# A change to a kernel

A Trainium2 kernel in Tile. Each change is traced through the code before it is run; then its result is given, and at the end why.

## The inputs

From the reference program:

~~~python
D_MODEL = 2048
BATCH = 1
SEQ = 256
DEPTH = 2
DEC_BATCH = 8
DEC_SEQ = 1
PAST_LEN = 2048
PAGE_SIZE = 128
N_MIXERS = 2
N_CONV_LAYERS = (DEPTH + 1) // N_MIXERS
N_HGRN_LAYERS = DEPTH // N_MIXERS
D_CONV = D_MODEL
CONV_WIDTH = 31
HGRN_EXPAND = 128
HGRN_HEADS = D_MODEL // HGRN_EXPAND
HGRN_DK = HGRN_EXPAND
HGRN_DV = D_MODEL // HGRN_HEADS
CHUNK = 64
D_FF = 5632
FFN_WIDTH = 3
EPS = 1e-6
kernel_name = "hybrid_conformer_hgrn2_convffn_step"
_drawn_inputs = setup_inputs
def setup_inputs(seed: int = 0) -> dict:
    key = jax.random.key(seed)
    ks = jax.random.split(key, 32)
    def nrm(k, shape, scale):
        return jax.random.normal(k, shape, dtype=jnp.float32) * scale
    D = D_MODEL
    return {
        'x_prompt': nrm(ks[0], (BATCH, SEQ, D), 1.0),
        'x_sample': nrm(ks[1], (DEC_BATCH, DEC_SEQ, D), 1.0),
        'state_conv': nrm(ks[2], (N_CONV_LAYERS, DEC_BATCH, CONV_WIDTH - 1, D_CONV), 0.5),
        'state_hgrn': nrm(ks[3], (N_HGRN_LAYERS, DEC_BATCH, HGRN_HEADS, HGRN_DK, HGRN_DV), 0.3),
        'state_ffn': nrm(ks[4], (DEPTH, DEC_BATCH, FFN_WIDTH - 1, 2 * D_FF), 1.0),
        'norm_mix': 1.0 + nrm(ks[5], (DEPTH, D), 0.02),
        'norm_ffn': 1.0 + nrm(ks[6], (DEPTH, D), 0.02),
        'norm_final': 1.0 + nrm(ks[7], (D,), 0.02),
        'conv_w_pw1': nrm(ks[8], (N_CONV_LAYERS, D, 2 * D_CONV), D ** -0.5),
        'conv_b_pw1': nrm(ks[9], (N_CONV_LAYERS, 2 * D_CONV), 0.02),
        'conv_w_dw': nrm(ks[10], (N_CONV_LAYERS, CONV_WIDTH, D_CONV), CONV_WIDTH ** -0.5),
        'conv_b_dw': nrm(ks[11], (N_CONV_LAYERS, D_CONV), 0.02),
        'conv_ln_g': 1.0 + nrm(ks[12], (N_CONV_LAYERS, D_CONV), 0.02),
        'conv_ln_b': nrm(ks[13], (N_CONV_LAYERS, D_CONV), 0.02),
        'conv_w_pw2': nrm(ks[14], (N_CONV_LAYERS, D_CONV, D), D_CONV ** -0.5),
        'conv_b_pw2': nrm(ks[15], (N_CONV_LAYERS, D), 0.02),
        'hgrn_w_q': nrm(ks[16], (N_HGRN_LAYERS, D, HGRN_HEADS * HGRN_DK), D ** -0.5),
        'hgrn_w_f': nrm(ks[17], (N_HGRN_LAYERS, D, HGRN_HEADS * HGRN_DK), D ** -0.5),
        'hgrn_w_i': nrm(ks[18], (N_HGRN_LAYERS, D, HGRN_HEADS * HGRN_DV), D ** -0.5),
        'hgrn_w_g': nrm(ks[19], (N_HGRN_LAYERS, D, D), D ** -0.5),
        'hgrn_w_o': nrm(ks[20], (N_HGRN_LAYERS, D, D), D ** -0.5),
        'hgrn_lb_raw': nrm(ks[21], (N_HGRN_LAYERS, HGRN_HEADS * HGRN_DK), 1.0),
        'hgrn_norm_g': 1.0 + nrm(ks[22], (N_HGRN_LAYERS, D), 0.02),
        'ffn_w_up': nrm(ks[23], (DEPTH, D, 2 * D_FF), D ** -0.5),
        'ffn_w_dw': nrm(ks[24], (DEPTH, FFN_WIDTH, 2 * D_FF), FFN_WIDTH ** -0.5),
        'ffn_b_dw': nrm(ks[25], (DEPTH, 2 * D_FF), 0.02),
        'ffn_w_down': nrm(ks[26], (DEPTH, D_FF, D), D_FF ** -0.5),
    }
def setup_inputs(seed=0):
    import zlib
    import numpy as np
    out = dict(_drawn_inputs(seed))
    spreads = {}
    factors = {'norm_final': 7.904,
     'conv_ln_g': 3.535,
     'conv_ln_b': 3.67,
     'hgrn_norm_g': 22.235,
     'ffn_b_dw': 2.981,
     'norm_ffn': 2.761,
     'conv_b_pw2': 4.614}
    for name, (base, spread) in spreads.items():
        noise = np.random.default_rng([zlib.crc32(name.encode()), seed]).standard_normal(out[name].shape)
        drawn = base * np.exp(spread * noise) if base else spread * noise
        out[name] = __import__('jax').numpy.asarray(drawn.astype(out[name].dtype))
    for name, factor in factors.items():
        out[name] = (out[name] * factor).astype(out[name].dtype)
    return out
~~~

## The kernel

This version passes the check below. Parts that the changes do not touch are left out, as marked.

~~~python
from contextlib import ExitStack
from itertools import zip_longest
import concourse.bass as bass
import concourse.tile as tile
from concourse import mybir
from concourse._compat import with_exitstack
F32 = mybir.dt.float32
F32R = mybir.dt.float32r
I32 = mybir.dt.int32
AF = mybir.ActivationFunctionType
ALU = mybir.AluOpType
AX = mybir.AxisListType
PSUM = bass.MemoryType.PSUM
DRAM = bass.MemoryType.DRAM
P = 128
D = 2048
KT = D // P
SEQ = 256
NB = 8
T = SEQ + NB
CW = 31
HEADS = 16
DFF = 5632
FT = DFF // P
CHUNKS = 4
FC = FT // CHUNKS
EPS = 1e-6
LV = [0, 1, 2, 4, 8, 16, 32]
_FIELDS = [
    ("norm_mix", 2 * KT), ("lb_raw", KT), ("b_pw1", 2 * KT), ("b_dw", KT), ("ln_g", KT), ("ln_b", KT), ("b_pw2", KT),
    ("norm_ffn", 2 * KT), ("norm_final", KT), ("hgrn_g", KT), ("w_dw", KT * CW),
    ("ffn_w", 2 * 2 * FT * 3), ("ffn_b", 2 * 2 * FT),
]
COL, NPAR = {}, 0
# ... lines 35 to 44 stand in the diff
HGRN, _g = [], 0
for _h in range(HEADS):
    HGRN += [("hf", _h), ("hq", _h), ("hi", _h)]
    if _h in GATE_AFTER:
        HGRN.append(("hg", _g))
        _g += 1
HGRN += [("hg", _h) for _h in range(_g, HEADS)]
# ... lines 52 to 63 stand in the diff
    x = [xall[:, k, :] for k in range(KT)]
    par = cp.tile([P, NPAR], F32, tag="par", name="par")
    cst = cp.tile([P, P + len(LV) * 64], F32, tag="cst", name="cst")
    ones = cp.tile([P, P], F32, tag="ones", name="ones")
    vec.memset(ones, 1.0)
    near = COL["w_dw"]
    nc.sync.dma_start(par[:, :near], a["par"][:, :near])
    ident = cst[:, :P]
    def pcol(name, i):
        c = COL[name] + i
        return par[:, c : c + 1]
    order = []
    for i in range(KT):
        order += [("pw1", i), ("pw1", KT + i)]
    order += [("pw2", i) for i in range(KT)]
    def ffn_order(layer):
        ups = [[(f"up{layer}", j) for f in range(c * FC, c * FC + FC) for j in (f, FT + f)] for c in range(CHUNKS)]
        dns = [[(f"dn{layer}", c * KT + n) for n in range(KT)] for c in range(CHUNKS)]
        seq = ups[0]
        for c in range(1, CHUNKS):
            seq = seq + ups[c] + dns[c - 1]
        return seq + dns[-1]
    order += ffn_order(0)
    order += HGRN
    order += [("ho", i) for i in range(KT)]
    order += ffn_order(1)
    raw, parts = {}, {}
    cnt = dict(load=0, hi=0, lo=0, use=0)
    def depth(key):
        return FC if key[0].startswith("dn") else KT
    def load(between=None):
        if cnt["load"] < len(order):
            key = order[cnt["load"]]
            w = wp.tile([P, KT, P], F32, tag="w", name=f"w_{key[0]}_{key[1]}")
# ... lines 98 to 106 left out
    def split_hi():
        if cnt["hi"] < len(order):
            key = order[cnt["hi"]]
            cnt["hi"] += 1
            if key in NATIVE:
                parts[key] = (raw.pop(key), None)
                return
            kk = depth(key)
            wh = wp.tile([P, KT, P], F32R, tag="wh", name=f"wh_{key[0]}_{key[1]}")
            act.copy(wh[:, :kk, :], raw[key][:, :kk, :])
            parts[key] = (wh, None)
    def split_lo():
        if cnt["lo"] < len(order):
            key = order[cnt["lo"]]
            cnt["lo"] += 1
            if key in NATIVE:
                return
            kk = depth(key)
            wl = wp.tile([P, KT, P], F32R, tag="wl", name=f"wl_{key[0]}_{key[1]}")
            wh = parts[key][0]
            vec.tensor_tensor(out=wl[:, :kk, :], in0=raw.pop(key)[:, :kk, :], in1=wh.bitcast(F32)[:, :kk, :], op=ALU.subtract)
            parts[key] = (wh, wl)
    def upto(what, fn, i):
        while cnt[what] < min(i, len(order)):
            fn()
    todo = [([], [], []) for _ in range(12)]
    def later(slots, fn, last=False, first=False):
        todo[slots][0 if first else 2 if last else 1].append(fn)
    def turn():
        todo.append(([], [], []))
        return todo.pop(0)
    def flush():
        for _ in range(len(todo)):
# ... lines 140 to 142 left out
    def step(pt, ww, k, last, rhs, full):
        wh, wl = ww
        if wl is None:
            pe.matmul(pt[:, :T], wh[:, k, :], full[k], start=(k == 0), stop=last)
# ... lines 147 to 150 left out
        pe.matmul(pt[:, :T], wl[:, k, :], rh, start=False, stop=last)
    def slot(keys, rhs, full=None, ahead=AHEAD):
        upto("hi", split_hi, cnt["use"] + len(keys))
        upto("lo", split_lo, cnt["use"] + len(keys))
        pts = []
        for key in keys:
            assert order[cnt["use"]] == key, (order[cnt["use"]], key)
            cnt["use"] += 1
            pts.append((bank(f"p_{key[0]}_{key[1]}"), parts.pop(key)))
        upto("load", load, cnt["use"] - 1 + LOADS)
        for k in range(depth(keys[0])):
            for pt, ww in pts:
                step(pt, ww, k, k == depth(keys[0]) - 1, rhs, full)
        begin, early, late = turn()
        for fn in begin:
            fn()
        upto("hi", split_hi, cnt["use"] + ahead)
        for fn in early:
            fn()
        upto("lo", split_lo, cnt["use"] + ahead)
        for fn in late:
            fn()
        return [pt for pt, _ in pts]
    def rsqrt_steps(y, v, t):
        yi = y.bitcast(I32)
        yield vec.tensor_scalar(out=yi, in0=v.bitcast(I32), scalar1=1, scalar2=None, op0=ALU.arith_shift_right)
        yield vec.tensor_scalar(out=yi, in0=yi, scalar1=-1.0, scalar2=float(0x5F3759DF), op0=ALU.mult, op1=ALU.add)
        for _ in range(3):
# ... lines 179 to 182 left out
        for _ in rsqrt_steps(y, v, t):
            pass
    class Stats:
# ... lines 186 to 188 left out
        def square(self, src):
            sq = sp.tile([P, T], F32, tag="sq", name=f"sq_{self.name}_{self.n}", bufs=3)
            act.activation(sq, src, AF.Square)
            return sq
        def add(self, sq):
            self.last = sq
            if self.n == KT - 1 and self.apart:
                return
            if self.n == 0:
                self.acc = sp.tile([P, T], F32, tag="acc", name=f"acc_{self.name}")
                self.first = sq
            else:
                vec.tensor_tensor(out=self.acc, in0=self.first if self.n == 1 else self.acc, in1=sq, op=ALU.add)
            self.n += 1
        def finish(self, pt=None):
            if pt is None:
                pt = ps.tile([P, 512], F32, tag="st", name=f"st_{self.name}", bufs=1)
                pe.matmul(pt[:, :T], ones, self.acc, start=True, stop=True)
            v = sp.tile([P, T], F32, tag="nv", name=f"nv_{self.name}")
            t = sp.tile([P, T], F32, tag="nt", name=f"nt_{self.name}")
            vec.tensor_scalar(out=v, in0=pt[:, :T], scalar1=1.0 / D, scalar2=EPS, op0=ALU.mult, op1=ALU.add)
            rsqrt(self.y, v, t)
    def high(k, src, name, scale=None, h=None):
        if h is None:
            h = sp.tile([P, T], F32R, tag=f"h{k}", name=f"h_{name}_{k}")
        if scale is None:
            act.copy(h, src)
        else:
            act.activation(h, src, AF.Identity, scale=scale)
        return h
    def low(k, src, h, name, scale=None, lo=None):
        if lo is None:
            lo = sp.tile([P, T], F32R, tag=f"l{k}", name=f"l_{name}_{k}")
        if scale is None:
            vec.tensor_tensor(out=lo, in0=src, in1=h.bitcast(F32), op=ALU.subtract)
        else:
            vec.scalar_tensor_tensor(out=lo, in0=src, scalar=scale, in1=h.bitcast(F32), op0=ALU.mult, op1=ALU.subtract)
        return h, lo
    def residual(n, pt, st, hl, name, scale, bias=None):
        hold = {}
        def add():
            if bias is None:
                vec.tensor_tensor(out=x[n], in0=x[n], in1=pt[:, :T], op=ALU.add)
            else:
                vec.scalar_tensor_tensor(out=x[n], in0=pt[:, :T], scalar=bias, in1=x[n], op0=ALU.add, op1=ALU.add)
            if st is not None:
                hold["sq"] = st.square(x[n])
            if hl is not None:
                hl.append(high(n, x[n], name, scale(n)))
            elif st is not None:
                act.activation(x[n], x[n], AF.Identity, scale=pcol("norm_final", n))
        def rest():
            if hl is not None:
                hl[n] = low(n, x[n], hl[n], name, scale(n))
            if st is not None:
                st.add(hold["sq"])
        later(0, add)
        later(0, rest, last=True)
    lb = cp.tile([P, KT], F32, tag="lb", name="lb")
    lbc = cp.tile([P, KT], F32, tag="lbc", name="lbc")
    def lower_bounds():
        r = par[:, COL["lb_raw"] : COL["lb_raw"] + KT].unsqueeze(2)
        e = cp.tile([P, KT, 1], F32, tag="e", name="e")
        vec.tensor_reduce(out=lb, in_=r, axis=AX.X, op=ALU.max)
        vec.tensor_tensor(out=e, in0=r, in1=lb.unsqueeze(2), op=ALU.subtract)
        act.activation(e, e, AF.Exp)
        vec.tensor_reduce(out=lb, in_=e, axis=AX.X, op=ALU.add)
        vec.reciprocal(lb, lb)
        vec.tensor_tensor(out=e, in0=e, in1=lb.unsqueeze(2), op=ALU.mult)
        vec.tensor_tensor(out=lb, in0=e[:, :, 0], in1=e[:, :, 0], op=ALU.subtract)
        vec.tensor_scalar(out=lbc, in0=lb, scalar1=-1.0, scalar2=1.0, op0=ALU.mult, op1=ALU.add)
    with ExitStack() as ph:
        gp = ph.enter_context(tc.tile_pool(name="gp", bufs=1))
        cstate = gp.tile([P, KT, CW - 1, NB], F32, tag="cstate", name="cstate")
        lower_bounds()
        load(lambda k: nc.sync.dma_start(xall[:, k : k + 4, :], a["x"][:, k : k + 4, :]))
        upto("load", load, 2)
        nc.sync.dma_start(par[:, near:], a["par"][:, near:])
        upto("load", load, 3)
        nc.sync.dma_start(cstate, a["cs"])
        st = Stats("mix0")
        xr = []
        for k in range(KT):
            sq = st.square(x[k])
            t = sp.tile([P, T], F32, tag=f"h{k}", name=f"xr{k}")
            vec.tensor_scalar(out=t, in0=x[k], scalar1=pcol("norm_mix", k), scalar2=None, op0=ALU.mult)
            st.add(sq)
            xr.append(t)
        csum = gp.tile([P, KT, NB], F32, tag="csum", name="csum")
        ulast = gp.tile([P, KT, CW - 1 + NB], F32, tag="ulast", name="ulast")
        wall = par[:, COL["w_dw"] : COL["w_dw"] + KT * CW].rearrange("p (k j) -> p k j", j=CW)
        def conv_state():
            vec.tensor_tensor(out=cstate, in0=cstate, in1=wall[:, :, : CW - 1].unsqueeze(3).to_broadcast((P, KT, CW - 1, NB)),
                              op=ALU.mult)
# ... lines 283 to 288 stand in the diff
        def summed(i):
            sq = m.pop(("sq", i))
            if i == 0:
                m["d"] = gp.tile([P, T], F32, tag="dsum", name="dsum")
                m["q"] = gp.tile([P, T], F32, tag="qsum", name="qsum")
                vec.tensor_copy(m["d"], c[i])
                vec.tensor_copy(m["q"], sq)
            else:
                vec.tensor_tensor(out=m["d"], in0=m["d"], in1=c[i], op=ALU.add)
                vec.tensor_tensor(out=m["q"], in0=m["q"], in1=sq, op=ALU.add)
        def sigmoid(i, pg):
            sg = m["sg", i] = gp.tile([P, T], F32, tag="sg", name=f"sg{i}", bufs=2)
            if i == 0:
                vec.tensor_tensor(out=sg, in0=pg[:, :T], in1=st.y, op=ALU.mult)
                pg = sg
# ... lines 304 to 361 stand in the diff
                m["s"] = sp.tile([P, T], F32, tag="acc", name="s0")
                vec.tensor_tensor(out=m["s"], in0=c[0], in1=c[1], op=ALU.add)
            elif 1 < i < NM:
                vec.tensor_tensor(out=m["s"], in0=m["s"], in1=ci, op=ALU.add)
            if i == NM - 1:
                later(0, centre, last=True)
            if i > NM:
                summed(i)
        def centre():
            pm = ps.tile([P, 512], F32, tag="st", name="pm0", bufs=1)
            pe.matmul(pm[:, :T], ones, m["s"], start=True, stop=True)
            m["m0"] = gp.tile([P, T], F32, tag="m0", name="m0")
            act.mul(m["m0"], pm[:, :T], 1.0 / (NM * P))
        def catch_up():
            for j in range(NM + 1):
                vec.tensor_tensor(out=c[j], in0=c[j], in1=m["m0"], op=ALU.subtract)
                square(j)
                if j > 0:
                    summed(j - 1)
            summed(NM)
        xg = []
        def normalise():
            st.finish()
            for k in range(KT):
# ... lines 386 to 409 stand in the diff
            if i == NM:
                later(2, catch_up, last=True)
# ... lines 412 to 418 stand in the diff
        p1 = ps.tile([P, 512], F32, tag="st", name="p_mu", bufs=1)
        p2 = bank("p_var")
        for pt, own, last in (p1, m["d"], c[-1]), (p2, m["q"], m["sq", KT - 1]):
            pe.matmul(pt[:, :T], ones, own, start=True, stop=False)
            pe.matmul(pt[:, :T], ones, last, start=False, stop=True)
        act.activation(tmp, p1[:, :T], AF.Square, scale=1.0 / D)
        act.mul(mu, p1[:, :T], 1.0 / D)
        vec.scalar_tensor_tensor(out=var, in0=p2[:, :T], scalar=1.0 / D, in1=tmp, op0=ALU.mult, op1=ALU.subtract)
        vec.tensor_scalar(out=var, in0=var, scalar1=EPS, scalar2=None, op0=ALU.add)
        upto("hi", split_hi, cnt["use"] + 3)
        halves = [tuple(z[:, lo : lo + T // 2] for z in (rl, var, tmp)) for lo in (0, T // 2)]
        for _ in zip(*[rsqrt_steps(*z) for z in halves]):
            pass
        hl = []
        lows = gp.tile([P, KT, T], F32R, tag="cstate", name="lows")
        for i in range(KT):
            vec.tensor_tensor(out=c[i], in0=c[i], in1=mu, op=ALU.subtract)
            vec.tensor_tensor(out=c[i], in0=c[i], in1=rl, op=ALU.mult)
            act.activation(c[i], c[i], AF.Silu, scale=pcol("ln_g", i), bias=pcol("ln_b", i))
            hl.append(high(i, c[i], "ln", h=gp.tile([P, T], F32R, tag=f"xg{i}", name=f"h_ln_{i}")))
            if i == KT // 2:
                upto("lo", split_lo, cnt["use"] + 3)
        def lowers():
            for i in range(KT):
                hl[i] = low(i, c[i], hl[i], "ln", lo=lows[:, i, :])
# ... lines 444 to 446 left out
        for g in [[0, 1]] + [[n] for n in range(2, KT)]:
            pts = slot([("pw2", n) for n in g], hl, c)
            for n, pt in zip(g, pts):
                residual(n, pt, st, nxt, "ffn0", lambda k: pcol("norm_ffn", k), pcol("b_pw2", n))
        flush()
        hl = nxt
    def conv_ffn(layer, hl, rs, scale):
        rstd = rs.y
        with ExitStack() as ph:
            fp = ph.enter_context(tc.tile_pool(name="fp", bufs=2))
            f1 = ph.enter_context(tc.tile_pool(name="f1", bufs=1))
            old = [f1.tile([P, 2 * FT, NB], F32, tag=f"old{r}", name=f"old{layer}_{r}") for r in range(2)]
# ... lines 459 to 465 left out
            def state():
                vec.tensor_tensor(out=pre, in0=old[0], in1=wv[:, :, 0:1].to_broadcast((P, 2 * FT, NB)), op=ALU.mult)
                vec.tensor_tensor(out=old[0], in0=old[1], in1=wv[:, :, 1:2].to_broadcast((P, 2 * FT, NB)), op=ALU.mult)
                vec.tensor_tensor(out=pre, in0=pre, in1=old[0], op=ALU.add)
            later(0, rs.finish, last=True)
            later(0, state, last=True)
            def half(j, which):
                pt, = slot([(f"up{layer}", j)], hl)
                h = fp.tile([P, T], F32, tag="h" + which, name=f"H{layer}_{j}")
                cc = fp.tile([P, T], F32, tag="c" + which, name=f"C{layer}_{j}")
                def evac():
                    vec.tensor_tensor(out=h, in0=pt[:, :T], in1=rstd, op=ALU.mult)
                    act.activation(cc, h, AF.Identity, scale=wv[:, j, 2:3], bias=pcol("ffn_b", layer * 2 * FT + j))
                    act.copy(new[:, j, :], h[:, SEQ - 2 :])
                def conv():
                    for d in (1, 2):
                        vec.scalar_tensor_tensor(out=cc[:, d:SEQ], in0=h[:, : SEQ - d], scalar=wv[:, j, 2 - d : 3 - d],
                                                 in1=cc[:, d:SEQ], op0=ALU.mult, op1=ALU.add)
                    vec.tensor_tensor(out=cc[:, SEQ:], in0=cc[:, SEQ:], in1=pre[:, j, :], op=ALU.add)
# ... lines 485 to 487 left out
            def up(f):
                gh = fp.tile([P, T], F32R, tag="gh", name=f"gh{layer}_{f}", bufs=2 * FC)
                gl = fp.tile([P, T], F32R, tag="gl", name=f"gl{layer}_{f}", bufs=2 * FC)
# ... lines 491 to 493 left out
                def gate():
                    vec.tensor_tensor(out=cu, in0=cg, in1=cu, op=ALU.mult)
                    act.copy(gh, cu)
                later(1, gate)
                later(1, lambda: vec.tensor_tensor(out=gl, in0=cu, in1=gh.bitcast(F32), op=ALU.subtract), last=True)
                return gh, gl
            st = Stats(f"after{layer}", apart=scale is None)
            nxt = None if scale is None else []
            def down(ch, g):
                end = ch == CHUNKS - 1
                for n in range(KT):
                    pt, = slot([(f"dn{layer}", ch * KT + n)], g)
                    residual(n, pt, st if end else None, nxt if end else None, f"after{layer}", scale)
# ... lines 507 to 518 left out
    with ExitStack() as ph:
        hp = ph.enter_context(tc.tile_pool(name="hp", bufs=2))
# ... lines 521 to 523 left out
        later(0, st.finish, last=True)
# ... lines 525 to 528 left out
        AT = [h1.tile([P, 2, P], F32, tag=f"AT{i}", name=f"AT{i}") for i in range(2)]
# ... lines 530 to 534 left out
        def windows():
            for tag in ("acc", "nv"):
                z = sp.tile([P, T], F32, tag=tag, name=f"alone_{tag}")
                vec.memset(z, 0.0)
                alone.append(z)
            m["pos"] = ps.tile([P, 512], F32, tag="st", name="pos", bufs=1)
# ... lines 541 to 545 left out
        def gated_by(b):
            at = G[b][:, 0, 0, 1:]
            n = SEQ // (2 * b)
            return bass.AP(at.tensor, at.offset, [at.ap[0], [2, n], [2 * n - 1, 2]])
        heads = [dict() for _ in range(HEADS)]
# ... lines 551 to 554 left out
        def forget(h, pt):
# ... lines 556 to 562 left out
            act.activation(k, z, AF.Sigmoid, scale=-1.0)
            act.activation(z, z, AF.Sigmoid)
            act.activation(k, k, AF.Identity, scale=lbc[:, h : h + 1])
            act.activation(gated_by(1), z[:, :SEQ].rearrange("p (n s) -> p n s", s=2), AF.Identity,
                           scale=lbc[:, h : h + 1], bias=lb[:, h : h + 1])
            act.activation(fs, z[:, SEQ:], AF.Identity, scale=lbc[:, h : h + 1], bias=lb[:, h : h + 1])
# ... lines 569 to 572 left out
        def doubling(h, lo, hi):
            d = heads[h]
            if lo == 1:
                qk = d["qk"]
                q = qk[:, 0, :]
                vec.tensor_tensor(out=q, in0=d.pop("zq"), in1=q, op=ALU.mult)
                two = lambda t: t[:, :SEQ].rearrange("p (n s) -> p n s", s=2)
                vec.tensor_tensor(out=two(qk[:, 1, :]), in0=two(q), in1=gated_by(1), op=ALU.mult)
                d["R"] = {1: qk[:, 1:3, :]}
            R = d["R"]
            b = lo
            while b < hi:
                n = SEQ // (2 * b)
                g = G[b]
                if 2 * b < SEQ:
                    vec.tensor_tensor(out=gated_by(2 * b), in0=g[:, 0, :, 1].rearrange("p (n s) -> p n s", s=2),
                                      in1=g[:, 1, :, 0].rearrange("p (n s) -> p n s", s=2), op=ALU.mult)
                    R[2 * b] = h1.tile([P, 2, T], F32, tag=f"R{2 * b}", name=f"R{2 * b}_{h}")
                    old, new = (t[:, :, :SEQ].rearrange("p r (n m) -> p r n m", m=b) for t in (R[b], R[2 * b]))
# ... lines 592 to 597 left out
        def value(h, pt):
            d = heads[h]
            v = d["v"] = hp.tile([P, T], F32, tag="v", name=f"v{h}")
            act.copy(v, pt[:, :T])
        def flip(h):
            d = heads[h]
            v = d["v"]
            pv = d["pv"] = bank(f"pv{h}")
            for i in range(2):
                pe.transpose(pv[:, i * P : (i + 1) * P], v[:, i * P : (i + 1) * P], ident)
            pe.transpose(pv[:NB, 2 * P : 3 * P], v[:, SEQ:], ident)
        rtok = h1.tile([P, 3], F32, tag="rtok", name="rtok")
        def turned():
            pr = bank("p_rtok")
            for i in range(2):
                pe.transpose(pr[:, i * P : (i + 1) * P], rstd[:, i * P : (i + 1) * P], ident)
            pe.transpose(pr[:NB, 2 * P : 3 * P], rstd[:, SEQ:], ident)
            act.copy(rtok[:, :2], pr[:, : 2 * P].rearrange("p (i t) -> p i t", i=2)[:, :, 0])
            act.copy(rtok[:NB, 2:3], pr[:NB, 2 * P : 2 * P + 1])
        def rows(h):
            d = heads[h]
            pv = d.pop("pv")
            vs = hp.tile([NB, P], F32, tag="vs", name=f"vs{h}", bufs=1)
            act.activation(vs, pv[:NB, 2 * P : 3 * P], AF.Identity, scale=rtok[:NB, 2:3])
            V = d["V"] = hp.tile([P, 2, P], F32, tag="V", name=f"V{h}", bufs=1)
            for i in range(2):
                act.activation(V[:, i, :], pv[:, i * P : (i + 1) * P], AF.Identity, scale=rtok[:, i : i + 1])
            vd = dp.tile([NB, P], F32, tag="vd", name=f"vd{h}")
            nc.sync.dma_start(vd, vs)
            vb = d["vb"] = hp.tile([P, NB, P], F32, tag="vb", name=f"vb{h}", bufs=1)
            nc.sync.dma_start(vb, vd.rearrange("b v -> (b v)").partition_broadcast(P).rearrange("p (b v) -> p b v", b=NB))
# ... lines 629 to 635 stand in the diff
                for hf in range(2):
                    for i in range(P // B):
                        s = hf * P + i * B
                        pe.matmul(pl[i * B : i * B + B, hf, l, :], key[:, s : s + B], query[:, s : s + B], start=True, stop=True)
            for hf in range(2):
                for r in range(0, P, 64):
                    s = hf * P + r
                    pe.matmul(pa[r : r + B, P + 64 + hf * B : P + 64 + hf * B + B], R[B][:, 1, s : s + B],
                              R[B][:, 0, s + B : s + 64], start=True, stop=True)
            for hf in range(2):
                for i in range(2):
                    r, s = 2 * hf + i, hf * P
                    pe.matmul(pa[r * B : r * B + B, P : P + 64], R[64][:, 1, s + i * B : s + i * B + B],
                              R[64][:, 0, s + 64 : s + P], start=True, stop=True)
            pe.matmul(pa[:, :P], R[128][:, 1, :P], R[128][:, 0, P:SEQ], start=True, stop=True)
            for i, k in enumerate((K, R[128][:, 1, P:SEQ])):
                pe.transpose(pa[:, (2 + i) * P : (3 + i) * P], k, ident)
        def select(h):
            d = heads[h]
            pa, pl, W = d.pop("pa"), d.pop("pl"), AT[h % 2]
            Kt = d["Kt"] = hp.tile([P, 2, P], F32, tag="Kt", name=f"Kt{h}", bufs=1)
            act.copy(Kt, pa[:, 2 * P :].rearrange("p (i k) -> p i k", i=2))
            for hf in range(2):
                act.copy(W[:64, hf, 64:], pa[hf * 64 : hf * 64 + 64, P : P + 64])
            A1 = d["A1"] = hp.tile([P, P], F32, tag="A1", name=f"A1_{h}", bufs=1)
            act.copy(A1, pa[:, :P])
            for r in range(0, P, 64):
                act.copy(W[r : r + B, :, r + B : r + 64], pa[r : r + B, P + 64 : 2 * P].rearrange("p (o t) -> p o t", o=2))
            vec.tensor_tensor(out=pl, in0=pl, in1=mask, op=ALU.mult)
            wd = heads[h]["wd"] = hp.tile([P, 2, B], F32, tag="wd", name=f"wd{h}", bufs=1)
            vec.tensor_reduce(out=wd, in_=pl.rearrange("p o l t -> p o t l"), axis=AX.X, op=ALU.add)
        def place(h):
            for r in range(0, P, B):
                act.copy(AT[h % 2][r : r + B, :, r : r + B], heads[h]["wd"][r : r + B])
        def decay(h):
# ... lines 671 to 673 left out
            act.copy(d["ks"], d["qk"][:, 2, SEQ:])
            act.copy(alone[h % 2][:, HEADS - 1 : 32 * NB : 32], d["qk"][:, 0, SEQ:])
            for b in range(NB):
                act.activation(sm[:, b, :], sm[:, b, :], AF.Identity, scale=fs[:, b : b + 1])
        def sample_state(h):
            d = heads[h]
            k, sm, vb = d["ks"], d["sm"], d["vb"]
            for b in range(NB):
                yield vec.scalar_tensor_tensor(out=sm[:, b, :], in0=vb[:, b, :], scalar=k[:, b : b + 1], in1=sm[:, b, :],
                                               op0=ALU.mult, op1=ALU.add)
            nc.sync.dma_start(a["o_hs"][h].rearrange("p (b v) -> p b v", b=NB), sm)
        def outputs(h):
            d = heads[h]
            Kt, V, A1, W = d["Kt"], d["V"], d["A1"], AT[h % 2]
            po = d["po"] = bank(f"po{h}")
# ... lines 689 to 701 left out
        def squares(h):
            d = heads[h]
            po = d["po"]
            junk = hp.tile([P, P], F32, tag="junk", name=f"junk{h}", bufs=1)
# ... lines 706 to 709 left out
            act.copy(So, po[:, 2 * P : 3 * P])
            nc.sync.dma_start(a["o_hp"][h], So)
        def head_norm(h):
# ... lines 713 to 716 left out
            vec.tensor_scalar(out=ss, in0=ss, scalar1=1.0 / P, scalar2=EPS, op0=ALU.mult, op1=ALU.add)
            yield from rsqrt_steps(d["rr"], ss, tt)
        def sample_state_and_norm(h):
            for _ in zip_longest(sample_state(h), head_norm(h)):
                pass
        def normed(h):
            d = heads[h]
            po, rr = d.pop("po"), d["rr"]
            on = d["on"] = hp.tile([P, 2, P], F32, tag="on", name=f"on{h}", bufs=1)
# ... lines 726 to 756 left out
        def sample_sum():
            m["ps"] = bank("p_so")
            pe.matmul(m["ps"][:, :P], ones, m["sq"], start=True, stop=True)
        def sample_norm():
            two = hp.tile([P, 2, P], F32, tag="V", name="sample_two", bufs=1)
            r, v = two[:, 0, :], two[:, 1, :]
            vec.tensor_scalar(out=v, in0=m["ps"][:, :P], scalar1=1.0 / P, scalar2=EPS, op0=ALU.mult, op1=ALU.add)
            rsqrt(r, v, m["sq"])
            turn = lambda t: t.rearrange("p (g j h) -> p g j h", g=NG, h=HEADS)
            vec.tensor_tensor(out=o2[:, :, SEQ:].rearrange("p h (j g) -> p g j h", g=NG), in0=turn(m["pc"][:, :P]), in1=turn(r),
# ... lines 767 to 774 left out
        def free_lows():
            yield h1.tile([P, T], F32R, tag="G1", name="l_o_G")
            for tag, n in ("qk", 2), ("sm", 2), ("vb", 1):
                for i in range(n):
                    t = hp.tile([P, 3, T], F32R, tag=tag, name=f"l_o_{tag}{i}", bufs=n)
                    yield from (t[:, j, :] for j in range(3))
        his, los = free_highs(), free_lows()
        def parted(last):
            lo, hi = len(ohl), last + 1
            for h in range(lo, hi):
                ohl.append(high(h, o2[:, h, :], "o", h=next(his)))
            for h in range(lo, hi):
                ohl[h] = low(h, o2[:, h, :], ohl[h], "o", lo=next(los))
        def samples_gated(lo, hi):
            assert all(heads[h]["gated"] for h in range(lo, hi))
            vec.tensor_tensor(out=o2[:, lo:hi, SEQ:], in0=o2[:, lo:hi, SEQ:], in1=gss[:, lo:hi, :], op=ALU.mult)
        for name, h in HGRN:
            pt, = slot([(name, h)], hl)
            if name == "hf":
                later(0, lambda h=h, pt=pt: forget(h, pt), first=h > 0)
            elif name == "hq":
                if h == 0:
                    later(0, turned, last=True)
                    later(1, windows, last=True)
                later(0, lambda h=h, pt=pt: query(h, pt), first=True)
                later(0, lambda h=h: doubling(h, 1, 4), last=True)
            elif name == "hi":
                later(0, lambda h=h, pt=pt: value(h, pt), first=True)
                later(0, lambda h=h: doubling(h, 4, SEQ))
                later(1, lambda h=h: flip(h), last=True)
                later(1, lambda h=h: scores(h), last=True)
                later(2, lambda h=h: rows(h), first=True)
                later(2, lambda h=h: select(h))
                later(2, lambda h=h: place(h), last=True)
                later(3, lambda h=h: decay(h))
                later(3, lambda h=h: outputs(h), last=True)
                later(4, lambda h=h: squares(h), first=True)
                later(4, lambda h=h: sample_state_and_norm(h))
                if h < HEADS - 1:
                    later(5, lambda h=h: sample_outputs(h), last=True)
                later(5, lambda h=h: normed(h))
                later(6, lambda h=h: flop(h), last=True)
                later(7, lambda h=h: columns(h), first=True)
                if h == HEADS - 1:
                    later(4, lambda: sample_outputs(HEADS - 1), last=True)
                    later(5, sample_rows, first=True)
                    later(5, sample_columns, last=True)
                    later(6, sample_squares, first=True)
                    later(6, sample_sum, last=True)
                    later(7, sample_norm)
                    later(7, lambda: samples_gated(0, HEADS - 2), last=True)
                    later(8, lambda: samples_gated(HEADS - 2, HEADS), last=True)
            else:
                later(0, lambda h=h, pt=pt: gates(h, pt), first=True)
                later(0, lambda h=h: gated(h))
        flush()
        hl = ohl
        st = Stats("ffn1")
        nxt = []
        later(0, lambda: parted(HEADS - 1))
        for g in [[k] for k in range(KT)]:
            pts = slot([("ho", k) for k in g], hl, [o2[:, h, :] for h in range(HEADS)])
            for k, pt in zip(g, pts):
                residual(k, pt, st, nxt, "ffn1", lambda k: pcol("norm_ffn", KT + k))
        flush()
        hl = nxt
    _, st = conv_ffn(1, hl, st, None)
    with ExitStack() as ph:
        yp = ph.enter_context(tc.tile_pool(name="yp", bufs=1))
        Q = D // 4
        y = [yp.tile([P, D], F32, tag=f"y{i}", name=f"y{i}") for i in range(2)]
        ys = yp.tile([P, KT, NB], F32, tag="ys", name="ys")
        turned = {}
        def turn_back(i, c, pt):
# ... lines 849 to 855 stand in the diff
        for i in range(3):
            for src, first in (st.acc, True), (st.last, False):
                if i < 2:
                    pe.matmul(pt[:, i * P : i * P + 1], src[:, i * P : (i + 1) * P], ones[:, :1], start=first, stop=not first)
# ... lines 860 to 866 stand in the diff
            vec.tensor_scalar(out=v, in0=s, scalar1=1.0 / D, scalar2=EPS, op0=ALU.mult, op1=ALU.add)
            steps.append(rsqrt_steps(z, v, t))
            r.append(z)
        for _ in zip(*steps):
            pass
        for c in range(2, 4):
            for i in range(2):
                turn_back(i, c, bank(f"p_y{i}_{c}"))
        for c in range(4):
            d = slice(c * Q, (c + 1) * Q)
            act.activation(y[0][:, d], turned[0, c], AF.Identity, scale=r[0][:, 0:1])
            vec.tensor_scalar(out=y[1][:, d], in0=turned[1, c], scalar1=r[0][:, 1:2], scalar2=None, op0=ALU.mult)
            if c == 1:
                vec.tensor_tensor(out=ys, in0=xall[:, :, SEQ:], in1=r[1].unsqueeze(1).to_broadcast((P, KT, NB)), op=ALU.mult)
                nc.sync.dma_start(a["o_ys"], ys)
            for i in range(2):
                nc.sync.dma_start(a["o_y"][i * P : (i + 1) * P, d], y[i][:, d])
_OUT_SHAPES = {
    "o_y": (SEQ, D),
    "o_ys": (P, KT, NB),
    "o_conv_old": (P, KT, CW - 2, NB),
    "o_conv_new": (P, KT, CW - 1 + NB),
    "o_hp": (HEADS, P, P),
# ... lines 890 to 893 left out
def _layout(inputs):
# ... lines 895 to 905 left out
    m["cs"] = np.ascontiguousarray(g["state_conv"][0].transpose(2, 1, 0).reshape(KT, P, CW - 1, NB).transpose(1, 0, 2, 3))
    m["hs"] = np.ascontiguousarray(g["state_hgrn"][0].transpose(1, 2, 0, 3)).reshape(HEADS, P, NB * P)
    m["fs"] = np.ascontiguousarray(g["state_ffn"].transpose(0, 2, 3, 1).reshape(2, 2, 2 * FT, P, NB).transpose(0, 1, 3, 2, 4))
    m["pw1"] = tiles(g["conv_w_pw1"][0])
    m["pw2"] = tiles(g["conv_w_pw2"][0])
    for n in "qfig":
        m["h" + n] = tiles(g["hgrn_w_" + n][0])
    m["ho"] = tiles(g["hgrn_w_o"][0])
# ... lines 914 to 917 left out
    cols = {
        "w_dw": g["conv_w_dw"][0].T.reshape(KT, P, CW).transpose(1, 0, 2).reshape(P, KT * CW),
        "b_pw1": chans(g["conv_b_pw1"]), "b_dw": chans(g["conv_b_dw"]), "ln_g": chans(g["conv_ln_g"]),
# ... lines 921 to 926 left out
    m["par"] = np.ascontiguousarray(np.concatenate([cols[n] for n, _ in _FIELDS], axis=1))
# ... lines 928 to 932 left out
def _unpack(r):
    import numpy as np
    new = r["o_conv_new"].transpose(2, 1, 0).reshape(CW - 1 + NB, D)
    cold = r["o_conv_old"].transpose(3, 2, 1, 0).reshape(NB, CW - 2, D)
    fnew = r["o_ffn_new"].transpose(0, 3, 2, 1).reshape(2, 2 + NB, 2 * DFF)
    fold = r["o_ffn_old"].transpose(0, 3, 2, 1).reshape(2, NB, 2 * DFF)
    out = (
        r["o_y"][None],
        r["o_ys"].transpose(2, 1, 0).reshape(NB, 1, D),
        new[: CW - 1][None, None],
        r["o_hp"][None, None],
        fnew[:, None, :2],
        np.concatenate([cold, new[CW - 1 :][:, None]], axis=1)[None],
# ... lines 946 to 961 left out
~~~

## The check

Each version is built for the chip and then run in the instruction-level simulator with its race detector on. The run must end, and the outputs must be finite and agree with the reference within bounds. A version can fail by a data race, a semaphore race, a deadlock, NaN or inf, wrong values, a read of memory that it has not written, or a refusal by the build. The simulator fills memory that was never written with NaN and refuses most reads of bytes that still belong to an earlier tile. Tile gives a tile its slot at its first write; tiles of one tag take their slots in the order in which the code first writes them, while other ready work may be reordered; a deadlock over slots is found when the kernel is built. The race detector takes semaphore waits and drains, with what follows from them, as order. Queue order serves between TensorE's matmuls and transposes, except in the row-tile case below; on another engine it does not order a compute instruction's write after an earlier compute instruction's read, whatever the distance. It also counts as data races, when nothing orders them, two engines on one PSUM bank and 32-partition quadrant, reads included; two matmuls from different row tiles of one tiling mode into one bank and quadrant; and two Pool instructions in which different Q7 cores both read or both write the same 16 partitions, the cores being counted from each operand's start partition. A wait on an engine's compute instruction covers its earlier compute instructions. Most reads of SBUF or PSUM bytes last written under another tensor's name are refused, padding included.

## Change 1, to the kernel above

~~~diff
--- before.py
+++ after.py
@@ -35,10 +35,13 @@
 for _n, _w in _FIELDS:
     COL[_n] = NPAR
     NPAR += _w
-NATIVE = {("pw1", n) for n in range(2 * KT)} | {("pw2", 0), ("pw2", 1), ("ho", 0)}
+SPLIT = range(2, KT - 1)
+NATIVE = {("pw1", n) for n in range(2 * KT) if n - KT not in SPLIT} | {("pw2", 0), ("pw2", 1), ("ho", 0)}
 AHEAD = 2
 LOADS = 4
-TE = 17
+ODD = 8
+FAR = 19
+FAR_LAST, FAR_PE = 12, 17
 B = 32
 NL = len(LV) - 1
 GATE_AFTER = (3, 4, 6, 7, 9, 10, 12, 13, 15)
@@ -52,12 +55,12 @@
 @with_exitstack
 def kernel_body(ctx: ExitStack, tc: tile.TileContext, a: dict):
     nc = tc.nc
-    vec, act, pe = nc.vector, nc.scalar, nc.tensor
-    ctx.enter_context(tc.manual_schedule(engines={mybir.EngineType.PE, mybir.EngineType.Activation, mybir.EngineType.DVE}))
+    vec, act, pe, pool = nc.vector, nc.scalar, nc.tensor, nc.gpsimd
+    ctx.enter_context(tc.manual_schedule(engines={mybir.EngineType.PE, mybir.EngineType.Activation, mybir.EngineType.DVE, mybir.EngineType.Pool}))
     cp = ctx.enter_context(tc.tile_pool(name="cp", bufs=1))
     sp = ctx.enter_context(tc.tile_pool(name="sp", bufs=1))
     wp = ctx.enter_context(tc.tile_pool(name="wp", bufs=3))
-    ps = ctx.enter_context(tc.tile_pool(name="ps", bufs=6, space=PSUM))
+    ps = ctx.enter_context(tc.tile_pool(name="ps", bufs=5, space=PSUM))
     def bank(name):
         return ps.tile([P, 512], F32, tag="pt", name=name)
     xall = cp.tile([P, KT, T], F32, tag="x", name="x")
@@ -283,6 +286,9 @@
             vec.tensor_reduce(out=csum, in_=cstate.rearrange("p k j b -> p k b j"), axis=AX.X, op=ALU.add)
         NM = 4
         c, m = [], {}
+        us = [gp.tile([P, CW - 1 + T], F32, tag=f"u{i}", name=f"u{i}") for i in range(3)]
+        for t in us:
+            pool.memset(t[:, : CW - 1], 0.0)
         def square(i):
             sq = m["sq", i] = sp.tile([P, T], F32, tag="sq", name=f"sq_ln_{i}", bufs=3)
             act.activation(sq, c[i], AF.Square)
@@ -304,58 +310,78 @@
             act.activation(sg, pg[:, :T], AF.Sigmoid, bias=pcol("b_pw1", KT + i))
         def glu(i, pa):
             sg = m.pop(("sg", i))
-            u = gp.tile([P, T], F32, tag="u", name=f"u{i}", bufs=3)
+            u = us[i % 3][:, CW - 1 :]
             if i == 0:
                 vec.tensor_tensor(out=u, in0=pa[:, :T], in1=st.y, op=ALU.mult)
                 pa = u
             vec.scalar_tensor_tensor(out=u, in0=pa[:, :T], scalar=pcol("b_pw1", i), in1=sg, op0=ALU.add, op1=ALU.mult)
             m[i] = u
+            act.copy(ulast[:, i, :], u[:, SEQ - CW + 1 :])
+        def weight(i, d):
+            return pcol("w_dw", i * CW + CW - 1 - d)
+        def tap(i, dst, d, first):
+            vec.scalar_tensor_tensor(out=dst[:, d - first : SEQ - first], in0=m[i][:, : SEQ - d], scalar=weight(i, d),
+                                     in1=dst[:, d - first : SEQ - first], op0=ALU.mult, op1=ALU.add)
+        def begin_sums(i):
+            u, padded = m[i], us[i % 3]
+            both = ps.tile([P, 512], F32, tag="pl", name=f"sums{i}", bufs=2)
+            even, odd = m["even", i], m["odd", i] = both[:, :T], both[:, T : T + SEQ - ODD]
+            act.activation(even, u, AF.Identity, scale=weight(i, 0), bias=pcol("b_dw", i))
+            act.activation(odd, u[:, : SEQ - ODD], AF.Identity, scale=weight(i, ODD))
+            last = i == KT - 1
+            top = FAR_LAST if last else FAR
+            far = m["far", i] = gp.tile([P, T], F32, tag="far", name=f"far{i}", bufs=2)
+            two = gp.tile([P, 2, SEQ - FAR_LAST], F32, tag="two", name=f"two{i}")[:, :, : SEQ - top]
+            if i <= NM:
+                pool.memset(far, 0.0)
+            else:
+                act.mul(far, m["m0"], -1.0)
+            def product(out, d):
+                act.activation(out, padded[:, CW - 1 + top - d : CW - 1 + SEQ - d], AF.Identity, scale=weight(i, d))
+            for d in range(top, FAR_PE if last else CW):
+                if d < top + 2:
+                    product(two[:, d - top, :], d)
+                elif (d - top) % 2 == 0:
+                    more = gp.tile([P, 2, SEQ - FAR_LAST], F32, tag="more", name=f"more{i}_{d}", bufs=2)[:, :, : SEQ - top]
+                    product(more[:, 0, :], d)
+                    if last and d == FAR_PE - 1:
+                        pool.tensor_tensor(out=two[:, 0, :], in0=two[:, 0, :], in1=more[:, 0, :], op=ALU.add)
+                else:
+                    product(more[:, 1, :], d)
+                    pool.tensor_tensor(out=two, in0=two, in1=more, op=ALU.add)
+            for r in range(2):
+                pool.tensor_tensor(out=far[:, top:SEQ], in0=far[:, top:SEQ], in1=two[:, r, :], op=ALU.add)
+            near = [d for d in range(1, ODD)], [d for d in range(ODD + 1, top)]
+            while len(near[1]) > len(near[0]) + 1:
+                near[0].append(near[1].pop())
+            m["taps", i] = [t for pair in zip_longest(*near) for t in ((even, pair[0], 0), (odd, pair[1], ODD)) if t[1]]
+        def taps(i, n):
+            for dst, d, first in m["taps", i][:n]:
+                tap(i, dst, d, first)
+            m["taps", i] = m["taps", i][n:]
+        def end_sums(i):
+            assert not m.pop(("taps", i))
+            even, odd, far = m.pop(("even", i)), m.pop(("odd", i)), m.pop(("far", i))
             ci = gp.tile([P, T], F32, tag=f"c{i}", name=f"c{i}")
             c.append(ci)
-            act.activation(ci, u, AF.Identity, scale=pcol("w_dw", i * CW + CW - 1), bias=pcol("b_dw", i))
-            act.copy(ulast[:, i, :], u[:, SEQ - CW + 1 :])
+            vec.tensor_tensor(out=even[:, SEQ:], in0=even[:, SEQ:], in1=csum[:, i, :], op=ALU.add)
+            vec.tensor_tensor(out=ci, in0=even, in1=far, op=ALU.add)
+            vec.tensor_tensor(out=ci[:, ODD:SEQ], in0=odd, in1=ci[:, ODD:SEQ], op=ALU.add)
+            if i == KT - 1:
+                vec.tensor_tensor(out=ci[:, FAR_PE:SEQ], in0=ci[:, FAR_PE:SEQ], in1=m["pt"][:, FAR_PE:SEQ], op=ALU.add)
+            if i > NM:
+                square(i)
         diag = {}
         def diagonals():
-            free = [sp.tile([P, 2, P], F32, tag=f"l{k}", name=f"diag{k}") for k in range((TE + 1) // 2)]
-            for j in range(TE):
-                diag[j] = free[j // 2][:, j % 2, :]
-                act.activation(diag[j], ident, AF.Identity, scale=pcol("w_dw", (KT - 1) * CW + j))
+            free = gp.tile([P, CW - FAR_PE, P], F32, tag="cstate", name="diag")
+            for d in range(FAR_PE, CW):
+                diag[d] = free[:, d - FAR_PE, :]
+                act.activation(diag[d], ident, AF.Identity, scale=weight(KT - 1, d))
         def diagonal_taps():
             u = m[KT - 1]
             pt = m["pt"] = bank("p_taps")
-            for j in range(TE - 1, -1, -1):
-                d = CW - 1 - j
-                pe.matmul(pt[:, d:SEQ], diag[j], u[:, : SEQ - d], start=(j == TE - 1), stop=(j == 0))
-        def taps(i, lo, hi):
-            u, ci = m[i], c[i]
-            if hi == CW - 1:
-                part = m["part", i] = gp.tile([P, T], F32, tag="part", name=f"part{i}", bufs=2)
-                w = pcol("w_dw", i * CW + CW - 2)
-                if i <= NM:
-                    vec.memset(part[:, :1], 0.0)
-                    vec.tensor_scalar(out=part[:, 1:SEQ], in0=u[:, : SEQ - 1], scalar1=w, scalar2=None, op0=ALU.mult)
-                    vec.tensor_copy(part[:, SEQ:], csum[:, i, :])
-                else:
-                    m0 = m["m0"]
-                    vec.scalar_tensor_tensor(out=part[:, 1:SEQ], in0=u[:, : SEQ - 1], scalar=w, in1=m0[:, 1:SEQ],
-                                             op0=ALU.mult, op1=ALU.subtract)
-                    vec.tensor_scalar(out=part[:, :1], in0=m0[:, :1], scalar1=-1.0, scalar2=None, op0=ALU.mult)
-                    vec.tensor_tensor(out=part[:, SEQ:], in0=csum[:, i, :], in1=m0[:, SEQ:], op=ALU.subtract)
-                hi -= 1
-            for j in range(hi - 1, lo - 1, -1):
-                d = CW - 1 - j
-                dst = ci if d % 2 == 0 else m["part", i]
-                vec.scalar_tensor_tensor(out=dst[:, d:SEQ], in0=u[:, : SEQ - d], scalar=pcol("w_dw", i * CW + j),
-                                         in1=dst[:, d:SEQ], op0=ALU.mult, op1=ALU.add)
-            if lo == TE and i == KT - 1:
-                d = CW - TE
-                vec.tensor_tensor(out=ci, in0=ci, in1=m.pop(("part", i)), op=ALU.add)
-                vec.tensor_tensor(out=ci[:, d:SEQ], in0=ci[:, d:SEQ], in1=m["pt"][:, d:SEQ], op=ALU.add)
-                square(i)
-            elif lo == 0:
-                vec.tensor_tensor(out=ci, in0=ci, in1=m.pop(("part", i)), op=ALU.add)
-                if i > NM:
-                    square(i)
+            for d in range(FAR_PE, CW):
+                pe.matmul(pt[:, d:SEQ], diag[d], u[:, : SEQ - d], start=(d == FAR_PE), stop=(d == CW - 1))
         def gathered(i):
             ci = c[i]
             if i == 1:
@@ -386,24 +412,32 @@
                 g = gp.tile([P, T], F32, tag=f"xg{k}", name=f"xg{k}")
                 vec.tensor_tensor(out=g, in0=xr[k], in1=st.y, op=ALU.mult)
                 xg.append(g)
+        xhl = []
+        def high_parts():
+            xhl.extend(high(k, xg[k], "xg") for k in range(KT))
+        def low_parts():
+            xhl[:] = [low(k, xg[k], xhl[k], "xg") for k in range(KT)]
         later(0, normalise, last=True)
         later(2, conv_state, last=True)
+        later(2, high_parts, last=True)
+        later(3, low_parts)
         for i in range(KT):
             first = i == 0
             if i == 1:
                 nc.sync.dma_start(cst, a["cst"])
                 nc.sync.dma_start(a["o_conv_old"], a["cs"][:, :, 1:, :])
-            pa, = slot([("pw1", i)], None, xr if first else xg)
-            pg, = slot([("pw1", KT + i)], None, xr if first else xg, ahead=AHEAD if i < KT - 1 else 0)
+            pa, = slot([("pw1", i)], xhl, xr if first else xg)
+            pg, = slot([("pw1", KT + i)], xhl, xr if first else xg, ahead=AHEAD if i < KT - 1 else 0)
             later(0, lambda i=i, pg=pg: sigmoid(i, pg), first=True)
             later(0, lambda i=i, pa=pa: glu(i, pa))
+            later(0, lambda i=i: begin_sums(i))
             if i == KT - 1:
                 later(0, diagonal_taps)
-                later(0, lambda i=i: taps(i, TE, 30), last=True)
+                later(0, lambda i=i: (taps(i, CW), end_sums(i)), last=True)
                 continue
-            later(0, lambda i=i: taps(i, 16, 30), last=True)
-            later(1, lambda i=i: taps(i, 3, 16))
-            later(2, lambda i=i: taps(i, 0, 3))
+            later(0, lambda i=i: taps(i, 8), last=True)
+            later(1, lambda i=i: taps(i, CW))
+            later(2, lambda i=i: end_sums(i))
             later(2, lambda i=i: gathered(i), last=True)
             if i == KT - 3:
                 later(0, diagonals, last=True)
@@ -412,7 +446,7 @@
         flush()
         nc.sync.dma_start(a["o_conv_new"], ulast)
         upto("load", load, cnt["use"] + 3)
-        mu = gp.tile([P, T], F32, tag="mu", name="mu")
+        mu = gp.tile([P, T], F32, tag="far", name="mu", bufs=2)
         var = sp.tile([P, T], F32, tag="nv", name="var")
         tmp = sp.tile([P, T], F32, tag="nt", name="tmp")
         rl = sp.tile([P, T], F32, tag="rstd", name="rstd_ln", bufs=2)
@@ -629,7 +663,7 @@
         def scores(h):
             d = heads[h]
             R, qk, K = d["R"], d["qk"], d["K"]
-            pl = d["pl"] = ps.tile([P, 2, NL, B], F32, tag="pl", name=f"pl{h}", bufs=1)
+            pl = d["pl"] = ps.tile([P, 2, NL, B], F32, tag="pl", name=f"pl{h}", bufs=2)
             pa = d["pa"] = bank(f"pa{h}")
             for l, b in enumerate(LV[:NL]):
                 key, query = (qk[:, 2, :], qk[:, 0, :]) if b == 0 else (R[b][:, 1, :], R[b][:, 0, :])
@@ -849,7 +883,6 @@
             turned[i, c] = pt
             for j in range(4):
                 pe.transpose(pt[:, j * P : (j + 1) * P], x[4 * c + j][:, i * P : (i + 1) * P], ident)
-        pl = ps.tile([P, 512], F32, tag="pl", name="p_y", bufs=1)
         pt = ps.tile([P, 512], F32, tag="st", name="p_ss", bufs=1)
         for i in range(2):
             turn_back(i, 0, bank(f"p_y{i}_0"))
@@ -860,7 +893,7 @@
                 else:
                     pe.matmul(pt[:, SEQ:T], ones, src[:, SEQ:], start=first, stop=not first)
         for i in range(2):
-            turn_back(i, 1, bank(f"p_y{i}_1") if i else pl)
+            turn_back(i, 1, ps.tile([P, 512], F32, tag="pl", name=f"p_y{i}_1", bufs=2))
         steps, r = [], []
         for s, w in (pt[:, 0:SEQ:P], 2), (pt[:, SEQ:T], NB):
             v, t, z = (yp.tile([P, w], F32, tag=f"{name}{w}", name=f"final_{name}{w}") for name in "vtr")
~~~

### Trace

1. Hunks in order.
 - Constants: `SPLIT = range(2, KT - 1)` takes keys ("pw1",18..30) out of `NATIVE`; `TE` goes, `ODD`, `FAR`, `FAR_LAST`, `FAR_PE` arrive.
 - Header: Pool joins the manual order; `ps` goes from 6 to 5 bufs.
 - `us`: three persistent u tiles [P,294] with 30 leading columns zeroed by Pool.
 - Conv: `begin_sums`, `taps`, `end_sums` use tags pl (2 bufs), far (2), two, more (2); diagonals move to tag cstate.
 - `xhl`: high and low parts in tags h{k}, l{k}.
 - `mu` moves to tag far.
 - `pl` in `scores` gets bufs=2; the final phase takes `p_y*_1` from pl.

2. Are the PSUM banks within eight? pt 5, st 1, pl 2 make 8. `both` has 512 columns: `even` takes 0..263, `odd` takes 264..511, which is T+248=512. Each sums tile fills exactly one bank.

3. Is every tap counted once? For i<15, top=19. ACT gives d=0 and d=8; `two` starts with d=19,20, and the `more` pairs are 21/22 up to 29/30. near starts as 1..7 and 9..18 (10 entries); 10>8 moves 18 over, then 9>9 fails. DVE therefore has 1..7,18 and 9..17. The union is 0..30. For i=15, top=12: ACT and Pool take 12..16, with 16 added by the `d == FAR_PE - 1` branch; PE takes 17..30, DVE takes 1..7 and 9..11. This is complete too. An odd tap writes `dst[:, d-8:248]`, 256-d columns, equal to `u[:, :256-d]`.

4. Does a padded read leave the tile? `product` reads 30+top-d to 286-d. At d=30, top=19 this is 19..255, including zeroed columns 19..29. At d=12, top=12 it is 30..273. Output length is 256-top, 237 or 244, matching the slices. The zeros lie outside `us[i % 3][:, CW - 1 :]`, so later `glu` writes leave them alone. The unwritten half of the last `more` is never read.

5. Does `m["m0"]` exist for i=5? With pa_i as slot 2i and pg_i as 2i+1, `later(s)` after pg_i runs in slot 2i+2+s. `gathered(3)` runs late in slot 10, queues `centre` into slot 11, and `begin_sums(5)` runs in slot 12. Channel tiles 0..4 get a zero `far` and are centred in `catch_up`, late in slot 12; `end_sums(4)` is early in slot 12. Sample columns of `far` hold 0 or -m0, so even+csum+far is right there. csum is made in slot 2 and first used in slot 4.

6. Do sums or far slots overrun? `end_sums(i)` was queued for slot 2i+4 before `begin_sums(i+1)`, so i is closed before i+1 begins. At most two exist in any case. `mu` follows far15 in tag far and waits only for far14, already finished by DVE. ACT's write of `two` for i+1 waits for Pool's last read of `two` for i; Pool's inputs are older ACT instructions, so no cycle forms.

7. Are the operands legal? Pool touches only `us`, `far`, `two` and `more`, all SBUF, as the Trainium skill's PSUM page requires. In the conv sums DVE takes one PSUM tensor per instruction: even with csum, even with far, odd with ci, p_taps with ci, or a sum tile with u. The PSUM writes are fp32. All Pool operands start at partition 0, so each Q7 core stays on its own partitions.

8. Are bank accesses of ACT and DVE on `both` ordered? ACT initialises it, then DVE updates and reads it. These are accesses to one tracked tile, and same-bank pairs of two engines receive Tile's dependencies. The matmuls into `p_taps` begin at columns 17..255 with start, and each later d covers a narrower part, so has_written is set everywhere they add.

9. Are split weights met by ready operands? `high_parts` runs late in slot 2, `low_parts` in slot 3; the first split key is 18, in slot 5. `xhl[:] =` keeps the list object. The xr tiles under h{k} were last read by slot 1's matmuls and `normalise`. In slot n loads reach index n+3 and `split_hi` reaches n+2, both past the needed key. Only alternate keys use wh and wl, with 3 bufs. ahead=0 applies only on the last pg, as before. The helper lines of `load` and `step` are partly left out; the printed lines show no changed contract.

10. Is tag cstate safe? The state is last read in `conv_state`, slot 2; `diag` (14*128*4=7168 B) is written in slot 28, and read by PE in the flush. `lows` (16896 B) comes after. Each reuse follows the older tile's last reader.

11. Does SBUF fit? cp: x 16896, par 1408*4=5632, cst 2304, ones 512, lb/lbc/e 192: 25536. sp: h and l 33792, sq 3168, acc 1056, nv and nt 2112, rstd 2112: 42240. wp: 9*8192=73728. gp: cstate 16896, csum 512, ulast 2432, u 3*1184=3552 padded, dsum and qsum 2112, sg 2112, far 2112, two 1952, more 3904, c 16896, m0 1056, xg 16896: 70432. The total is 211936 B. About 212,800 B are usable, leaving about 900 B. It fits by the visible tiles, narrowly.

12. Do five pt banks suffice in HGRN? Let hi_h be slot S. pv and pa live from late S+2 to S+3, po from late S+4 to early S+6. With the next head three slots on, slot S+6 holds its own bank, slot S+5's, po, pv' and pa': five. The prior flop bank, if it is one, ends by S+5. Near the end, slot S+8 may hold two slot banks, flop, pc and p_so: also five. Bodies of `flop` and the sample helpers are left out.

13. Does the final phase hang? The pt tag has six tiles: c=0, 2, 3 for both i. The sixth, p_y1_3, needs one of the earlier five released, for which p_y0_0, released by ACT's c=0 output, serves. That activation needs only r, from the earlier st matmuls, and not p_y1_3. The old code likewise put seven tiles into six bufs. The pl tag holds exactly the two c=1 tiles.

14. Are removed parts still referenced? `part`, `TE` and old `taps` have no visible user left. `square(15)` still makes `m["sq", 15]`, since 15>NM, and c gains its last entry in `end_sums(15)`; `m["taps", 15]` is emptied by `taps(i, CW)` first.

15. No fault stands. The tightest points are SBUF, with about 1 KiB spare, and five pt banks in HGRN, counted at exactly five. The riskiest new access is the padded read across the Pool-zeroed columns and DVE's u, closed by `pool.memset(t[:, : CW - 1], 0.0)` and the lower index 19. The forecast is a pass.

Verdict before the run: it passes the check (chance of passing: 81 in 100).

### Result

The version passed the check. It also gave the right result on a Trainium2 chip.

## Why change 1 passed

A near version read memory that it had not written, or went out of bounds:

~~~text
RuntimeError: Attempt to read data for sbuf tensor csum_186 (id: 51) accessed memory that's uninitialized
~~~

From that version to this one:

~~~diff
--- before.py
+++ after.py
@@ -352,5 +352,4 @@
             for r in range(2):
                 pool.tensor_tensor(out=far[:, top:SEQ], in0=far[:, top:SEQ], in1=two[:, r, :], op=ALU.add)
-            vec.tensor_tensor(out=even[:, SEQ:], in0=even[:, SEQ:], in1=csum[:, i, :], op=ALU.add)
             near = [d for d in range(1, ODD)], [d for d in range(ODD + 1, top)]
             while len(near[1]) > len(near[0]) + 1:
@@ -366,4 +365,5 @@
             ci = gp.tile([P, T], F32, tag=f"c{i}", name=f"c{i}")
             c.append(ci)
+            vec.tensor_tensor(out=even[:, SEQ:], in0=even[:, SEQ:], in1=csum[:, i, :], op=ALU.add)
             vec.tensor_tensor(out=ci, in0=even, in1=far, op=ALU.add)
             vec.tensor_tensor(out=ci[:, ODD:SEQ], in0=odd, in1=ci[:, ODD:SEQ], op=ALU.add)
~~~

The easiest line to misplace is the new read of `csum` in PSUM sums. Its only writer shown is the `tensor_reduce` into `csum` in `conv_state`, queued before any slot by `later(2, conv_state, last=True)`, so it is issued late in slot 2. The work queued after `pg` of channel i with `later(s, ...)` is issued in slot 2i+2+s. Hence `begin_sums(0)` is issued among the early functions of slot 2, before `conv_state`, while `end_sums(0)`, queued with `later(2, ...)`, is issued in slot 4.

The near version had `vec.tensor_tensor(out=even[:, SEQ:], in0=even[:, SEQ:], in1=csum[:, i, :], op=ALU.add)` inside `begin_sums`. For i=0 it read `csum` before its writer, and the message names `csum_186` as uninitialized; channel 0 is the likely reader, since the message names no instruction. This version has the same line in `end_sums`, two slots after the write. The rule comes from the message and the code: a tile must be written before it is read in issue order, and Tile's dependency tracking cannot supply a write that the code issues later.

The other new accesses hold too: `pool.memset(t[:, : CW - 1], 0.0)` covers the padded reads, `centre` in slot 11 precedes `begin_sums(5)` in slot 12, and each sums tile fills one bank.

The trace in hindsight. The forecast was right. Step 5 decided it: "csum is made in slot 2 and first used in slot 4" is the order the near version broke, though the step never noted that `begin_sums(0)` is issued in slot 2 ahead of `conv_state`, and step 15 ranked the padded read higher. Recounted from the code: the tap sets, padded ranges, slot numbers, 512 PSUM columns, eight banks, and 211936 B against about 212,800 B. Steps 9 and 12 rested partly on left-out lines of `load`, `step`, `flop` and the sample helpers. The pass settles the doubts over the narrow SBUF fit and five `pt` banks in the build.

To carry over. When accumulation is split into functions queued for different slots, compute the slot and the early or late position of each moved read, for the first channel above all, and compare it with the queued writer of that tile.
